# Encoder layer: grouped and memory attention, pooling, gates, output projection

A Trainium2 kernel in Tile, and a series of changes to it. Each change is traced through the code, then its result is given.

The first phase normalises and transposes 512-token blocks, multiplies them by weight groups of up to 384 columns as hi/lo pairs, and stores queries, keys, values, pooled channels and gates in DRAM scratch. The second phase opens new pools and walks 688 slots, one 128-key chunk each: 34 slots per 128-token tile of the long sequence, which comes first, and 18 per tile of the short one. `scores` and `exp` run `LEAD` = 4 pieces ahead of the chunks, `values` runs `LAG` = 2 slots behind, and `later` and `fill` defer gates, mixing and the output projection. `manual_schedule` keeps the code order on PE, Activation, DVE and Pool, while the DMAs on `nc.sync` are not in its list. Buffer slots of each tag and generated semaphores order everything across engines.

## The inputs

The reference program's inputs, by name, type and shape:

~~~text
x_prompt: float32 [1, 1024, 1024]
x_sample: float32 [1, 2048, 1024]
mem_prompt: float32 [1, 256, 1024]
mem_sample: float32 [1, 256, 1024]
norm_pre: float32 [1, 1024]
norm_post: float32 [1, 1024]
w_in: float32 [1, 1024, 2304]
pool_w: float32 [1, 4, 64, 64]
pool_scale: float32 [1, 256]
q_norm: float32 [1, 64]
k_norm: float32 [1, 64]
mem_norm: float32 [1, 1024]
w_mem_kv: float32 [1, 1024, 512]
w_out: float32 [1, 1024, 1024]
~~~

## The kernel

This version passes the check below.

~~~python
from contextlib import ExitStack
import concourse.bass as bass
import concourse.tile as tile
from concourse import mybir
from concourse.masks import make_identity
F32 = mybir.dt.float32
F32R = mybir.dt.float32r
AF = mybir.ActivationFunctionType
ALU = mybir.AluOpType
AX = mybir.AxisListType
PSUM = bass.MemoryType.PSUM
DRAM = bass.MemoryType.DRAM
D = 1024
NC = D // 128
EPS = 1e-6
NMEM = 256
SEQS = (("prompt", 1024), ("sample", 2048))
WINDOWS = (2, 4, 8, 16)
def encoder(ctx, tc, I, O):
    nc = tc.nc
    dram = ctx.enter_context(tc.tile_pool(name="scratch", bufs=1, space=DRAM))
    def scratch(name, shape):
        return dram.tile(shape, F32, name=name, tag=name)
    blocks = [(s, b) for s, (_, T) in enumerate(SEQS) for b in range(T // 512)]
    DQ = {}
    DQX = {}
    DG = {}
    for s, b in blocks:
        for t in range(4 * b, 4 * b + 4):
            for g in range(2):
                DQ[s, t, g] = scratch(f"dq{s}_{t}_{g}", [2, 64, 2, 2, 128])
        DQX[s, b] = scratch(f"dqx{s}_{b}", [2, 64, 4, 2, 2, 128])
        for kind in range(4):
            DG[s, b, kind] = scratch(f"dg{s}_{b}_{kind}", [128, 4, 2, 128])
    DP = [scratch(f"dp{s}", [128, 2, T]) for s, (_, T) in enumerate(SEQS)]
    DK = [scratch(f"dk{s}", [2, 2, 64, T]) for s, (_, T) in enumerate(SEQS)]
    DV = [scratch(f"dv{s}", [2, 128, T // 128, 128]) for s, (_, T) in enumerate(SEQS)]
    DKM = scratch("dkm", [2, 64, 4, 2, NMEM])
    DVM = [scratch(f"dvm{s}", [128, 2, 4, 128]) for s in range(2)]
    const = ctx.enter_context(tc.tile_pool(name="const", bufs=1))
    ident = const.tile([128, 128], F32, name="ident")
    make_identity(nc, ident)
    mhalf = const.tile([128, 8], F32, name="mhalf")
    nc.vector.memset(mhalf, -0.5)
    def rsqrt(pool, ss, n, count, tag):
        r = pool.tile([128, n], F32, name="rs", tag=tag)
        nc.vector.tensor_scalar(out=r, in0=ss, scalar1=1.0 / count, scalar2=EPS,
                                op0=ALU.mult, op1=ALU.add)
        nc.gpsimd.tensor_tensor(out=r, in0=r, in1=mhalf[:, 0:n], op=ALU.pow)
        return r
    def split(hi, lo, src):
        nc.scalar.copy(out=hi, in_=src)
        nc.vector.tensor_tensor(out=lo, in0=src, in1=hi.bitcast(F32), op=ALU.subtract)
    with ExitStack() as p1:
        one = p1.enter_context(tc.tile_pool(name="p1one", bufs=1))
        two = p1.enter_context(tc.tile_pool(name="p1two", bufs=2))
        psz = p1.enter_context(tc.tile_pool(name="psz", bufs=4, space=PSUM))
        pst = p1.enter_context(tc.tile_pool(name="pst", bufs=2, space=PSUM))
        SB = [("mem", 0, 1, 0)] + [("tok", s, 2, 2 * i) for s, (_, T) in enumerate(SEQS)
                                   for i in range(T // 1024)]
        def rows(sb, blk, i):
            kind, s, _, b0 = SB[sb]
            if kind == "mem":
                return I[("mem_prompt", "mem_sample")[i // 2]][0, 128 * (i % 2):128 * (i % 2) + 128]
            t = 512 * (b0 + blk) + 128 * i
            return I[("x_prompt", "x_sample")[s]][0, t:t + 128]
        gains = {}
        def hT_block(sb, blk):
            kind = SB[sb][0]
            if kind not in gains:
                gains[kind] = one.tile([128, D], F32, name="gain", tag="gain")
                src = I["mem_norm" if kind == "mem" else "norm_pre"]
                nc.sync.dma_start(out=gains[kind], in_=src.broadcast_to([128, D]))
            hi = two.tile([128, NC, 512], F32R, name="hT_hi", tag="hT_hi")
            lo = two.tile([128, NC, 512], F32R, name="hT_lo", tag="hT_lo")
            for i in range(4):
                x = two.tile([128, D], F32, name="x", tag="x", bufs=3)
                nc.sync.dma_start(out=x, in_=rows(sb, blk, i))
                junk = one.tile([128, D], mybir.dt.bfloat16, name="junk", tag="junk")
                ss = two.tile([128, 1], F32, name="ss", tag="ss")
                nc.scalar.activation(out=junk, in_=x, func=AF.Square, accum_out=ss)
                r = rsqrt(two, ss, 1, D, "rsx")
                nc.vector.scalar_tensor_tensor(out=x, in0=x, scalar=r[:, 0:1], in1=gains[kind],
                                               op0=ALU.mult, op1=ALU.mult)
                for half in range(2):
                    pt = pst.tile([128, 4, 128], F32, name="pt", tag="pt")
                    for c in range(4):
                        cc = 4 * half + c
                        nc.tensor.transpose(out=pt[:, c], in_=x[:, 128 * cc:128 * cc + 128],
                                            identity=ident)
                    cs = slice(4 * half, 4 * half + 4)
                    split(hi[:, cs, 128 * i:128 * i + 128], lo[:, cs, 128 * i:128 * i + 128], pt)
            return hi, lo
        def weights(src, pieces):
            n = sum(w for _, w in pieces)
            raw = one.tile([128, NC, 384], F32, name="wraw", tag="wraw")
            hi = two.tile([128, NC, 384], F32R, name="w_hi", tag="w_hi")
            lo = two.tile([128, NC, 384], F32R, name="w_lo", tag="w_lo")
            at = 0
            for start, w in pieces:
                nc.sync.dma_start(out=raw[:, :, at:at + w],
                                  in_=src[:, start:start + w].rearrange("(c p) f -> p c f", p=128))
                at += w
            split(hi[:, :, 0:n], lo[:, :, 0:n], raw[:, :, 0:n])
            return hi, lo
        def product(ps, terms):
            n = len(terms)
            for c, (sh, sl, mh, ml) in enumerate(terms):
                nc.tensor.matmul(ps, lhsT=sh, rhs=mh, start=c == 0, stop=False)
                nc.tensor.matmul(ps, lhsT=sh, rhs=ml, start=False, stop=False)
                nc.tensor.matmul(ps, lhsT=sl, rhs=mh, start=False, stop=c == n - 1)
        def natural(hT, w, i, col, width):
            ps = psz.tile([128, 512], F32, name="pz", tag="pz")
            tk = slice(128 * i, 128 * i + 128)
            product(ps[:, 0:width], [(hT[0][:, c, tk], hT[1][:, c, tk],
                                      w[0][:, c, col:col + width], w[1][:, c, col:col + width])
                                     for c in range(NC)])
            return ps[:, 0:width]
        def transposed(hT, w, col):
            ps = psz.tile([128, 512], F32, name="pz", tag="pz")
            f = slice(col, col + 128)
            product(ps, [(w[0][:, c, f], w[1][:, c, f], hT[0][:, c], hT[1][:, c]) for c in range(NC)])
            return ps
        NTT = SEQS[1][1] // 128
        def rope_tables():
            out = []
            raw = [two.tile([128, NTT, 64], F32, name="ropec", tag="ropec", bufs=1),
                   two.tile([128, NTT, 64], F32, name="ropes", tag="ropes", bufs=1)]
            for r, key in zip(raw, ("rope_c", "rope_s")):
                nc.sync.dma_start(out=r, in_=I[key].rearrange("(n p) d -> p n d", p=128))
            for key in ("k_norm", "q_norm"):
                g = one.tile([128, 2, 64], F32, name="hg", tag="hg" + key)
                nc.sync.dma_start(out=g[:, 0], in_=I[key].broadcast_to([128, 64]))
                sw = "p (x h r) -> p x h r"
                for h in range(2):
                    nc.gpsimd.tensor_copy(out=g[:, 1].rearrange(sw, x=2, h=2)[:, :, h],
                                          in_=g[:, 0].rearrange(sw, x=2, h=2)[:, :, 1 - h])
                pair = []
                for j in range(2):
                    if key == "q_norm":
                        t = raw[j]
                    else:
                        t = one.tile([128, NTT, 64], F32, name="ropek", tag=f"ropek{j}")
                    nc.gpsimd.tensor_tensor(out=t, in0=raw[j],
                                            in1=g[:, j:j + 1].broadcast_to([128, NTT, 64]),
                                            op=ALU.mult)
                    pair.append(t)
                out.append(pair)
            return out[1], out[0]
        rope_q, rope_k = rope_tables()
        def norm_rope(ps, parts, tt):
            n = sum(h for h, _ in parts)
            w = 64 * n
            z = two.tile([128, 384], F32, name="z", tag="z")
            sq = two.tile([128, 384], F32, name="sq", tag="sq")
            t1 = two.tile([128, 384], F32, name="t1", tag="t1")
            nc.scalar.copy(out=z[:, 0:w], in_=ps[:, 0:w])
            nc.scalar.activation(out=sq[:, 0:w], in_=ps[:, 0:w], func=AF.Square)
            ss = two.tile([128, 6], F32, name="ssh", tag="ssh")
            nc.vector.tensor_reduce(out=ss[:, 0:n],
                                    in_=sq[:, 0:w].rearrange("p (h d) -> p h d", d=64),
                                    axis=AX.X, op=ALU.add)
            r = rsqrt(two, ss[:, 0:n], n, 64, f"rsh{n}")
            h0 = 0
            for heads, (C, S) in parts:
                cols = slice(64 * h0, 64 * (h0 + heads))
                v3 = "p (h d) -> p h d"
                nc.gpsimd.tensor_tensor(
                    out=t1[:, cols].rearrange(v3, d=64), in0=z[:, cols].rearrange(v3, d=64),
                    in1=C[:, tt:tt + 1].broadcast_to([128, heads, 64]), op=ALU.mult)
                v5 = "p (h x s r) -> p h x s r"
                for s in range(2):
                    nc.gpsimd.tensor_tensor(
                        out=sq[:, cols].rearrange(v5, x=2, s=2, r=16)[:, :, :, s],
                        in0=z[:, cols].rearrange(v5, x=2, s=2, r=16)[:, :, :, 1 - s],
                        in1=S[:, tt:tt + 1].rearrange("p n (x s r) -> p n x s r", x=2, s=2)[:, :, :, s]
                        .broadcast_to([128, heads, 2, 16]), op=ALU.mult)
                h0 += heads
            nc.gpsimd.tensor_tensor(out=t1[:, 0:w], in0=t1[:, 0:w], in1=sq[:, 0:w], op=ALU.add)
            nc.gpsimd.tensor_tensor(
                out=t1[:, 0:w].rearrange("p (h d) -> p h d", d=64),
                in0=t1[:, 0:w].rearrange("p (h d) -> p h d", d=64),
                in1=r.unsqueeze(2).broadcast_to([128, n, 64]), op=ALU.mult)
            return t1
        def heads_transposed(src, npair):
            pt = pst.tile([128, 4, 128], F32, name="ptq", tag="ptq")
            for c in range(npair):
                nc.tensor.transpose(out=pt[:, c], in_=src[:, 128 * c:128 * c + 128], identity=ident)
            o = two.tile([128, 2, 3, 128], F32R, name="qst", tag="qst")
            split(o[:, 0, 0:npair], o[:, 1, 0:npair], pt[:, 0:npair])
            return o
        def store_heads(o, c, dst_hl_d_t, j):
            nc.sync.dma_start(out=dst_hl_d_t.rearrange("hl d t -> d hl t"),
                              in_=o[64 * j:64 * j + 64, :, c].bitcast(F32))
        def group_n0(s, b, hT, w):
            for i in range(4):
                tt = 4 * b + i
                ps = natural(hT, w, i, 0, 384)
                o = heads_transposed(norm_rope(ps, [(6, rope_q)], tt), 3)
                for j in range(2):
                    nc.sync.dma_start(
                        out=DQ[s, tt, 0][:, :, j].rearrange("hl d c t -> d hl c t"),
                        in_=o[64 * j:64 * j + 64, :, 0:2].bitcast(F32))
                    store_heads(o, 2, DQ[s, tt, 1][:, :, j, 0], j)
        def group_n1(s, b, hT, w):
            for i in range(4):
                tt = 4 * b + i
                ps = natural(hT, w, i, 0, 384)
                vst = two.tile([128, 2, 2, 64], F32R, name="vst", tag="vst")
                split(vst[:, :, 0], vst[:, :, 1], ps[:, 256:384].rearrange("p (g d) -> p g d", d=64))
                nc.sync.dma_start(out=DV[s][:, :, tt].rearrange("g p x -> p g x"),
                                  in_=vst.rearrange("p g hl d -> p g (hl d)").bitcast(F32))
                o = heads_transposed(norm_rope(ps, [(2, rope_q), (2, rope_k)], tt), 2)
                for j in range(2):
                    store_heads(o, 0, DQ[s, tt, 1][:, :, j, 1], j)
                    store_heads(o, 1, DK[s][j][:, :, 128 * tt:128 * tt + 128], j)
        pool_state = {}
        def pool_chunk(s, b, c, ps):
            T = SEQS[s][1]
            first, last = b == 0, 512 * (b + 1) == T
            L = 512 + 32
            u = two.tile([128, L], F32, name="u", tag=f"u{c}")
            if first:
                nc.vector.memset(u[:, 0:16], 0.0)
            else:
                nc.vector.tensor_copy(out=u[:, 0:16], in_=pool_state[c][:, 512:528])
            pool_state[c] = u
            nc.scalar.copy(out=u[:, 16:528], in_=ps)
            end = L if last else L - 16
            if last:
                nc.vector.memset(u[:, 528:L], 0.0)
            s2 = one.tile([128, L], F32, name="s2", tag="s2")
            s4 = one.tile([128, L], F32, name="s4", tag="s4")
            sm = one.tile([128, L], F32, name="sm", tag="sm")
            def add(out, a, sh, lo, hi, rows_):
                nc.gpsimd.tensor_tensor(out=out[rows_, lo:hi], in0=a[rows_, lo - sh[0]:hi - sh[0]],
                                        in1=a[rows_, lo + sh[1]:hi + sh[1]], op=ALU.add)
            lo, hi = (16 if first else 8), (528 if last else end - 8)
            every, low, high = slice(0, 128), slice(0, 64), slice(64, 128)
            if c == 0:
                add(sm, u, (1, 0), lo, hi, low)
                add(s2, u, (1, 0), 1, end, high)
                add(sm, s2, (1, 1), lo, hi, high)
            else:
                add(s2, u, (1, 0), 1, end, every)
                add(s4, s2, (1, 1), 2, end - 1, every)
                add(sm, s4, (2, 2), 4, end - 3, every)
                nc.vector.tensor_copy(out=s2[high, 4:end - 3], in_=sm[high, 4:end - 3])
                add(sm, s2, (4, 4), lo, hi, high)
            if first:
                nc.gpsimd.tensor_tensor(out=sm[:, 16:24], in0=sm[:, 16:24],
                                        in1=edge[:, c, 0:8], op=ALU.mult)
            if last:
                nc.gpsimd.tensor_tensor(out=sm[:, 520:528], in0=sm[:, 520:528],
                                        in1=edge[:, c, 8:16], op=ALU.mult)
            nc.vector.scalar_tensor_tensor(out=sm[:, lo:hi], in0=sm[:, lo:hi],
                                           scalar=invw[:, c:c + 1], in1=u[:, lo:hi],
                                           op0=ALU.mult, op1=ALU.subtract)
            at = lo
            while at < hi:
                n = min(512, hi - at)
                pm = psz.tile([128, 512], F32, name="pz", tag="pz")
                nc.tensor.matmul(pm[:, 0:n], lhsT=poolw[:, c], rhs=sm[:, at:at + n],
                                 start=True, stop=True)
                nc.vector.tensor_scalar(out=s4[:, at:at + n], in0=pm[:, 0:n],
                                        scalar1=pscale[:, c:c + 1], scalar2=None, op0=ALU.mult)
                at += n
            t0 = 512 * b - 16
            nc.sync.dma_start(out=DP[s][:, c, t0 + lo:t0 + hi], in_=s4[:, lo:hi])
        def gate_chunk(s, b, kind, c, ps):
            g = two.tile([128, 512], F32, name="gst", tag="gst")
            nc.scalar.activation(out=g, in_=ps, func=AF.Silu)
            nc.sync.dma_start(out=DG[s, b, kind][:, :, c],
                              in_=g.rearrange("p (i t) -> p i t", t=128))
        def qx_chunk(s, b, c, ps):
            o = two.tile([128, 2, 512], F32R, name="qxst", tag="qxst", bufs=1)
            split(o[:, 0], o[:, 1], ps)
            for j in range(2):
                for hl in range(2):
                    nc.sync.dma_start(
                        out=DQX[s, b][hl, :, :, j, c],
                        in_=o[64 * j:64 * j + 64, hl].rearrange("d (i t) -> d i t", t=128).bitcast(F32))
        CH = [(0, pool_chunk, (0,)), (128, pool_chunk, (1,)),
              (256, gate_chunk, (0, 0)), (384, gate_chunk, (0, 1))]
        CH += [(1280 + 128 * c, gate_chunk, (1 + c // 2, c % 2)) for c in range(4)]
        CH += [(1792 + 128 * c, qx_chunk, (c,)) for c in range(2)]
        CH += [(2048 + 128 * c, gate_chunk, (3, c)) for c in range(2)]
        def chunks_group(chunks):
            def run(s, b, hT, w):
                for k, (_, f, args) in enumerate(chunks):
                    f(s, b, *args, transposed(hT, w, 128 * k))
            pieces = []
            for col, _, _ in chunks:
                if pieces and pieces[-1][0] + pieces[-1][1] == col:
                    pieces[-1] = (pieces[-1][0], pieces[-1][1] + 128)
                else:
                    pieces.append((col, 128))
            return pieces, run
        w_in = I["w_in"][0]
        w_mem = I["w_mem_kv"][0]
        tok_groups = [(w_in, [(512, 384)], group_n0), (w_in, [(896, 384)], group_n1)]
        tok_groups += [(w_in, *chunks_group(CH[k:k + 3])) for k in range(0, 12, 3)]
        def mem_k(s, b, hT, w):
            for c in range(2):
                ps = transposed(hT, w, 128 * c)
                o = two.tile([128, 2, 512], F32R, name="qxst", tag="qxst", bufs=1)
                split(o[:, 0], o[:, 1], ps)
                for j in range(2):
                    nc.sync.dma_start(
                        out=DKM[:, :, 2 * c + j].rearrange("hl d s m -> d hl (s m)"),
                        in_=o[64 * j:64 * j + 64].bitcast(F32))
        def mem_v(s, b, hT, w):
            for i in range(4):
                ps = natural(hT, w, i, 0, 256).rearrange("p (h d) -> p h d", d=64)
                vst = two.tile([128, 4, 2, 64], F32R, name="vmst", tag="vmst", bufs=1)
                split(vst[:, :, 0], vst[:, :, 1], ps)
                nc.sync.dma_start(out=DVM[i // 2][:, i % 2],
                                  in_=vst.rearrange("p h hl d -> p h (hl d)").bitcast(F32))
        mem_groups = [(w_mem, [(0, 256)], mem_k), (w_mem, [(256, 256)], mem_v)]
        cur = [hT_block(0, 0)]
        nxt_w = weights(w_mem, mem_groups[0][1])
        poolw = one.tile([128, 2, 128], F32, name="poolw")
        nc.vector.memset(poolw, 0.0)
        pscale = one.tile([128, 2], F32, name="pscale")
        invw = one.tile([128, 2], F32, name="invw")
        edge = one.tile([128, 2, 16], F32, name="edge")
        nc.sync.dma_start(out=edge, in_=I["pool_edge"])
        for g in range(4):
            p = slice(64 * (g % 2), 64 * (g % 2) + 64)
            nc.sync.dma_start(out=poolw[p, g // 2, 64 * (g % 2):64 * (g % 2) + 64],
                              in_=I["pool_w"][0, g])
            nc.vector.memset(invw[p, g // 2:g // 2 + 1], 1.0 / WINDOWS[g])
        nc.sync.dma_start(out=pscale, in_=I["pool_scale"][0].rearrange("(c p) -> p c", p=128))
        for sb, (kind, s, nb, b0) in enumerate(SB):
            groups = mem_groups if kind == "mem" else tok_groups
            nxt = []
            for gi, (src, pieces, run) in enumerate(groups):
                w = nxt_w
                if gi + 1 < len(groups):
                    nxt_w = weights(groups[gi + 1][0], groups[gi + 1][1])
                elif sb + 1 < len(SB):
                    nxt_w = weights(tok_groups[0][0], tok_groups[0][1])
                final = gi + 1 == len(groups)
                for blk in range(nb):
                    if kind == "mem" and gi == 0 and blk == 0:
                        nxt.append(hT_block(sb + 1, 0))
                    run(s, b0 + blk, cur[blk], w)
                    if final and sb + 1 < len(SB) and len(nxt) < SB[sb + 1][2]:
                        nxt.append(hT_block(sb + 1, len(nxt)))
            cur = nxt
    with ExitStack() as p2:
        one = p2.enter_context(tc.tile_pool(name="p2one", bufs=1))
        two = p2.enter_context(tc.tile_pool(name="p2two", bufs=2))
        pss = p2.enter_context(tc.tile_pool(name="pss", bufs=2, space=PSUM))
        pst = p2.enter_context(tc.tile_pool(name="pst2", bufs=2, space=PSUM))
        psa = p2.enter_context(tc.tile_pool(name="psa", bufs=1, space=PSUM))
        pso = p2.enter_context(tc.tile_pool(name="pso", bufs=1, space=PSUM))
        K, V = {}, {}
        def load_K(s, kind):
            if kind == 2:
                k = one.tile([128, 4, NMEM], F32R, name="KM", tag="KM")
                nc.sync.dma_start(out=k.bitcast(F32),
                                  in_=DKM[:, :, :, s].rearrange("hl d h m -> (hl d) h m"))
            else:
                k = one.tile([128, 2048], F32R, name="K", tag=f"K{kind}")
                kd = DK[s][kind].rearrange("hl d t -> (hl d) t")
                for a in range(0, SEQS[s][1], 1024):
                    nc.sync.dma_start(out=k[:, a:a + 1024].bitcast(F32), in_=kd[:, a:a + 1024])
            K[s, kind] = k
        def load_V(s, kind):
            if kind == 2:
                v = one.tile([128, 2, 4, 128], F32R, name="VM", tag="VM")
                nc.sync.dma_start(out=v.bitcast(F32), in_=DVM[s])
            else:
                v = one.tile([128, 16, 128], F32R, name="V", tag=f"V{kind}")
                for a in range(0, SEQS[s][1] // 128, 8):
                    nc.sync.dma_start(out=v[:, a:a + 8].bitcast(F32), in_=DV[s][kind][:, a:a + 8])
            V[s, kind] = v
        npost = one.tile([128, D], F32, name="npost")
        nc.sync.dma_start(out=npost, in_=I["norm_post"].broadcast_to([128, D]))
        wo_hi = one.tile([128, NC, D], F32R, name="wo_hi")
        wo_lo = one.tile([128, NC, D], F32R, name="wo_lo")
        def load_w_out(c):
            raw = two.tile([128, D], F32, name="y", tag="y", bufs=1)
            nc.sync.dma_start(out=raw, in_=I["w_out"][0, 128 * c:128 * c + 128])
            split(wo_hi[:, c], wo_lo[:, c], raw)
        class Group:
            def __init__(self, s, t, kind):
                self.s, self.t, self.kind = s, t, kind
                self.parts = 1 if kind == 2 else SEQS[s][1] // 1024
                self.chunks = 2 if kind == 2 else 8
                self.pieces = 1 if kind == 2 else 4
                self.P, self.T = {}, {}
            def load(self):
                s, t = self.s, self.t
                if (s, self.kind) not in K:
                    load_K(s, self.kind)
                self.qa = two.tile([128, 2, 2, 128], F32R, name="qa", tag="qa")
                self.qb = two.tile([64, 2, 2, 128], F32R, name="qb", tag="qb")
                src = DQX[s, t // 4][:, :, t % 4] if self.kind == 2 else DQ[s, t, self.kind]
                for h in range(2):
                    nc.sync.dma_start(out=self.qa[64 * h:64 * h + 64].bitcast(F32), in_=src[0])
                nc.sync.dma_start(out=self.qb.bitcast(F32), in_=src[1])
                self.nb = two.tile([128, 4, 2], F32, name="nb", tag="nb", bufs=4)
                self.zs = two.tile([128, 4, 2], F32, name="zs", tag="zs", bufs=4)
            def load_late(self):
                s, t = self.s, self.t
                if (s, self.kind) not in V:
                    load_V(s, self.kind)
                self.gate = two.tile([128, 2, 128], F32, name="gate", tag="gate")
                nc.sync.dma_start(out=self.gate, in_=DG[s, t // 4, 1 + self.kind][:, t % 4])
            def scores(self, a, h):
                S = pss.tile([128, 1024], F32, name="S", tag="S")
                k = K[self.s, self.kind]
                def qk(o, h, k):
                    nc.tensor.matmul(o, lhsT=self.qa[:, h % 2, h // 2], rhs=k, start=True, stop=False)
                    nc.tensor.matmul(o, lhsT=self.qb[:, h % 2, h // 2], rhs=k[0:64], start=False, stop=True)
                if self.kind == 2:
                    for g in range(4):
                        qk(S[:, 256 * g:256 * g + 256], g, k[:, g])
                    nb, Sv = self.nb[:, :, 0], S.rearrange("p (h k) -> p h k", h=4)
                else:
                    for b in range(2):
                        at = 1024 * a + 512 * b
                        qk(S[:, 512 * b:512 * b + 512], h, k[:, at:at + 512])
                    nb, Sv = self.nb[:, h, a:a + 1], S
                nc.vector.tensor_reduce(out=nb, in_=Sv, axis=AX.X, op=ALU.max)
                nc.vector.tensor_scalar(out=nb, in0=nb, scalar1=-0.125, scalar2=None, op0=ALU.mult)
                self.S = S
            def exp(self, a, h):
                P = two.tile([128, 1024], F32, name="P", tag="P", bufs=8)
                w = NMEM if self.kind == 2 else 1024
                for g in range(4) if self.kind == 2 else (h,):
                    k = slice(g * w, g * w + w) if self.kind == 2 else slice(0, w)
                    nc.scalar.activation(out=P[:, k], in_=self.S[:, k], func=AF.Exp, scale=0.125,
                                         bias=self.nb[:, g, a:a + 1], accum_out=self.zs[:, g, a:a + 1])
                    self.P[a, g] = P[:, k]
            def weights_T(self, a, k):
                pt = pst.tile([128, 512], F32, name="pt2", tag="pt2")
                for h in range(4):
                    nc.tensor.transpose(out=pt[:, 128 * h:128 * h + 128],
                                        in_=self.P[a, h][:, 128 * k:128 * k + 128], identity=ident)
                hi = two.tile([128, 512], F32R, name="pT_hi", tag="pT_hi", bufs=3)
                lo = two.tile([128, 512], F32R, name="pT_lo", tag="pT_lo", bufs=3)
                split(hi, lo, pt)
                self.T[a, k] = hi, lo
            def values(self, a, k):
                if k == 0:
                    self.acc = psa.tile([128, 512], F32, name="acc", tag="acc")
                acc, last = self.acc, self.chunks - 1
                v = V[self.s, self.kind]
                for x, P in enumerate(self.T.pop((a, k))):
                    if self.kind < 2:
                        nc.tensor.matmul(acc, lhsT=v[:, 8 * a + k], rhs=P, start=(k, x) == (0, 0),
                                         stop=(k, x) == (last, 1))
                        continue
                    for h in range(4):
                        c = slice(128 * h, 128 * h + 128)
                        nc.tensor.matmul(acc[:, c], lhsT=v[:, k, h], rhs=P[:, c],
                                         start=(k, x, h) == (0, 0, 0), stop=(k, x, h) == (last, 1, 3))
            def sums_out(self, a):
                if a == 0:
                    self.o = two.tile([128, 2, 2, 128], F32, name="o", tag="o")
                t0 = two.tile([64, 512], F32, name="tmp0", tag="tmp0", bufs=1)
                t1 = two.tile([64, 512], F32, name="tmp1", tag="tmp1", bufs=1)
                nc.scalar.copy(out=t0, in_=self.acc[0:64])
                nc.scalar.copy(out=t1, in_=self.acc[64:128])
                v = "d (c j t) -> d c j t"
                for j in range(2):
                    nc.gpsimd.tensor_tensor(out=self.o[64 * j:64 * j + 64, a],
                                            in0=t0.rearrange(v, c=2, j=2)[:, :, j],
                                            in1=t1.rearrange(v, c=2, j=2)[:, :, j], op=ALU.add)
            def weigh(self):
                n = self.parts
                f = two.tile([128, 4, 2], F32, name="f", tag="f")
                rz = two.tile([128, 4], F32, name="rz", tag="rz")
                if n == 2:
                    lowest = two.tile([128, 4], F32, name="lowest", tag="lowest")
                    nc.vector.tensor_tensor(out=lowest, in0=self.nb[:, :, 0], in1=self.nb[:, :, 1], op=ALU.min)
                    nc.vector.tensor_tensor(out=f, in0=lowest.unsqueeze(2).broadcast_to([128, 4, 2]),
                                            in1=self.nb, op=ALU.subtract)
                    nc.scalar.activation(out=f, in_=f, func=AF.Exp)
                    nc.vector.tensor_tensor(out=self.zs, in0=self.zs, in1=f, op=ALU.mult)
                    nc.vector.tensor_tensor(out=rz, in0=self.zs[:, :, 0], in1=self.zs[:, :, 1], op=ALU.add)
                    nc.vector.reciprocal(out=rz, in_=rz)
                else:
                    nc.vector.memset(f, 1.0)
                    nc.vector.reciprocal(out=rz, in_=self.zs[:, :, 0])
                self.zb = two.tile([128, 2, 4, 64], F32, name="zb", tag="zb", bufs=1)
                for a in range(n):
                    nc.gpsimd.tensor_tensor(out=self.zb[:, a], in0=f[:, :, a:a + 1].broadcast_to([128, 4, 64]),
                                            in1=rz.unsqueeze(2).broadcast_to([128, 4, 64]), op=ALU.mult)
            def gates(self):
                n = self.parts
                pb = pst.tile([128, 512], F32, name="pt2", tag="pt2")
                for a in range(n):
                    for c in range(2):
                        at = 256 * a + 128 * c
                        nc.tensor.transpose(out=pb[:, at:at + 128],
                                            in_=self.zb[:, a, 2 * c:2 * c + 2].rearrange("p h d -> p (h d)"),
                                            identity=ident)
                self.gz = two.tile([128, 2, 2, 128], F32, name="gz", tag="gz")
                nc.vector.tensor_tensor(out=self.gz[:, 0:n],
                                        in0=pb[:, 0:256 * n].rearrange("p (a c t) -> p a c t", a=n, c=2),
                                        in1=self.gate.unsqueeze(1).broadcast_to([128, n, 2, 128]), op=ALU.mult)
            def mix_out(self, mix):
                o, c = self.o, 2 + 2 * self.kind
                if self.parts == 2:
                    nc.gpsimd.tensor_tensor(out=o, in0=o, in1=self.gz, op=ALU.mult)
                    store_mix(mix, c, o[:, 0], o[:, 1], ALU.add)
                else:
                    store_mix(mix, c, o[:, 0], self.gz[:, 0], ALU.mult)
        def store_mix(mix, c, a, b, op):
            hi, lo = mix[0][:, c:c + 2], mix[1][:, c:c + 2]
            nc.gpsimd.tensor_tensor(out=hi, in0=a, in1=b, op=op)
            nc.gpsimd.tensor_tensor(out=a, in0=a, in1=b, op=op)
            nc.gpsimd.tensor_tensor(out=lo, in0=a, in1=hi.bitcast(F32), op=ALU.subtract)
        class Output:
            def __init__(self, s, t):
                self.s, self.t = s, t
                self.mix = (two.tile([128, NC, 128], F32R, name="mix_hi", tag="mix_hi"),
                            two.tile([128, NC, 128], F32R, name="mix_lo", tag="mix_lo"))
                self.pg = pg = two.tile([128, 2, 128], F32, name="pg", tag="pg", bufs=1)
                self.pp = pp = two.tile([128, 2, 128], F32, name="pp", tag="pp", bufs=1)
                nc.sync.dma_start(out=pg, in_=DG[s, t // 4, 0][:, t % 4])
                nc.sync.dma_start(out=pp, in_=DP[s][:, :, 128 * t:128 * t + 128])
            def pool(self):
                store_mix(self.mix, 0, self.pp, self.pg, ALU.mult)
            def start(self):
                s, t = self.s, self.t
                self.x = two.tile([128, D], F32, name="xr", tag="xr", bufs=1)
                nc.sync.dma_start(out=self.x, in_=I[("x_prompt", "x_sample")[s]][0, 128 * t:128 * t + 128])
                self.y = two.tile([128, D], F32, name="y", tag="y", bufs=1)
                self.ss = two.tile([128, 2], F32, name="ssy", tag="ssy")
            def piece(self, h, c):
                if (h, c) == (0, 0):
                    self.start()
                if c == 0:
                    self.ps = pso.tile([128, 512], F32, name="py", tag="py")
                ps, mix = self.ps, self.mix
                cols = slice(512 * h, 512 * h + 512)
                nc.tensor.matmul(ps, lhsT=mix[0][:, c], rhs=wo_hi[:, c, cols], start=c == 0, stop=False)
                nc.tensor.matmul(ps, lhsT=mix[0][:, c], rhs=wo_lo[:, c, cols], start=False, stop=False)
                nc.tensor.matmul(ps, lhsT=mix[1][:, c], rhs=wo_hi[:, c, cols], start=False,
                                 stop=c == NC - 1)
            def half_out(self, h):
                cols = slice(512 * h, 512 * h + 512)
                junk = one.tile([128, 512], mybir.dt.bfloat16, name="junk2", tag="junk2")
                nc.scalar.copy(out=self.y[:, cols], in_=self.ps)
                nc.scalar.activation(out=junk, in_=self.y[:, cols], func=AF.Square,
                                     accum_out=self.ss[:, h:h + 1])
            def norm(self):
                s1 = two.tile([128, 1], F32, name="s1", tag="s1")
                nc.vector.tensor_tensor(out=s1, in0=self.ss[:, 0:1], in1=self.ss[:, 1:2], op=ALU.add)
                self.r = rsqrt(two, s1, 1, D, "rsy")
            def out(self):
                s, t, x, y = self.s, self.t, self.x, self.y
                nc.vector.scalar_tensor_tensor(out=y, in0=y, scalar=self.r[:, 0:1], in1=npost,
                                               op0=ALU.mult, op1=ALU.mult)
                nc.gpsimd.tensor_tensor(out=x, in0=x, in1=y, op=ALU.add)
                nc.sync.dma_start(out=O[("y_prompt", "y_sample")[s]][0, 128 * t:128 * t + 128], in_=x)
        groups = [Group(s, t, kind) for s in (1, 0) for t in range(SEQS[s][1] // 128) for kind in range(3)]
        chunks = [(g, a, k) for g in groups for a in range(g.parts) for k in range(g.chunks)]
        pieces = [(g, a, h) for g in groups for a in range(g.parts) for h in range(g.pieces)]
        LEAD, LAG = 4, 2
        later = {}
        def at(slot, f, *args):
            later.setdefault(slot, []).append(lambda: f(*args))
        def scores(p):
            g, a, h = pieces[p]
            if (a, h) == (0, 0):
                n = groups.index(g)
                for m in ((0, 1) if n == 0 else (n + 1,)):
                    if m < len(groups):
                        groups[m].load()
            g.scores(a, h)
        groups[0].load_late()
        mixes = {}
        fill = []
        order = {mybir.EngineType.PE, mybir.EngineType.Activation, mybir.EngineType.DVE,
                 mybir.EngineType.Pool}
        with tc.manual_schedule(engines=order):
            for p in range(LEAD):
                scores(p)
                pieces[p][0].exp(*pieces[p][1:])
            for c in range(NC):
                at(2 + 3 * c, load_w_out, c)
            slot = 0
            while slot < len(chunks) + LAG or later or fill:
                p = slot // 2 + LEAD
                if slot % 2 == 0 and p < len(pieces):
                    scores(p)
                if slot < len(chunks):
                    g, a, k = chunks[slot]
                    if (a, k) == (0, 0):
                        n = groups.index(g)
                        if n + 1 < len(groups):
                            groups[n + 1].load_late()
                        if g.kind == 0:
                            mixes[g.s, g.t] = Output(g.s, g.t)
                            at(slot + 6, mixes[g.s, g.t].pool)
                    if k == 0 and a == g.parts - 1:
                        g.weigh()
                        at(slot + (2 if g.kind == 2 else 5), g.gates)
                    g.weights_T(a, k)
                for f in later.pop(slot, ()):
                    f()
                if fill and (slot % 2 == 1 or g.s == 0):
                    y, h, c = fill.pop(0)
                    y.piece(h, c)
                    if c == NC - 1:
                        at(slot + 1, y.half_out, h)
                        if h == 1:
                            at(slot + 2, y.norm)
                            at(slot + 5, y.out)
                if 0 <= slot - LAG < len(chunks):
                    g, a, k = chunks[slot - LAG]
                    g.values(a, k)
                    if k == g.chunks - 1:
                        g.sums_out(a)
                        if a == g.parts - 1:
                            y = mixes[g.s, g.t]
                            at(slot + 1, g.mix_out, y.mix)
                            if g.kind == 2:
                                at(slot + 2, fill.extend, [(y, h, c) for h in range(2) for c in range(NC)])
                if slot % 2 == 1 and p < len(pieces):
                    pieces[p][0].exp(*pieces[p][1:])
                slot += 1
_INS = ("x_prompt", "x_sample", "mem_prompt", "mem_sample", "norm_pre", "norm_post", "w_in", "pool_w",
        "pool_scale", "q_norm", "k_norm", "mem_norm", "w_mem_kv", "w_out")
def _shape_constants():
    import numpy as np
    T = SEQS[1][1]
    freqs = np.power(np.float32(10000.0), -np.arange(16, dtype=np.float32) / np.float32(16))
    t = np.arange(T)
    row = (t // 64).astype(np.float32)[:, None] * freqs
    col = (t % 64).astype(np.float32)[:, None] * freqs
    c = np.concatenate([np.cos(row), np.cos(row), np.cos(col), np.cos(col)], axis=1)
    s = np.concatenate([-np.sin(row), np.sin(row), -np.sin(col), np.sin(col)], axis=1)
    edge = np.ones((128, 2, 16), np.float32)
    for g, w in enumerate(WINDOWS):
        p = slice(64 * (g % 2), 64 * (g % 2) + 64)
        for i in range(8):
            edge[p, g // 2, i] = w / (i + w - w // 2 - max(0, i - w // 2))
            e = i - 8
            edge[p, g // 2, 8 + i] = w / (min(0, e + w - w // 2) - (e - w // 2))
    return {"rope_c": c.astype(np.float32), "rope_s": s.astype(np.float32), "pool_edge": edge}
def kernel(**inputs):
    import numpy as np
    import concourse.bacc as bacc
    from concourse.bass_utils import run_bass_kernel_spmd
    nc = bacc.Bacc("TRN2", target_bir_lowering=False, num_devices=1)
    arrays = {n: np.ascontiguousarray(inputs[n]) for n in _INS}
    arrays.update(_shape_constants())
    I = {n: nc.dram_tensor(n, a.shape, mybir.dt.from_np(a.dtype), kind="ExternalInput").ap()
         for n, a in arrays.items()}
    O = {"y_" + n: nc.dram_tensor("y_" + n, (1, T, D), F32, kind="ExternalOutput").ap() for n, T in SEQS}
    with tile.TileContext(nc, schedule_with_timeline_sim=True) as tc, ExitStack() as ctx:
        encoder(ctx, tc, I, O)
    r = run_bass_kernel_spmd(nc, [arrays], core_ids=[0])
    return tuple(r.results[0]["y_" + n] for n, _ in SEQS)
~~~

## The check

Each version is built for the chip and then run in the instruction-level simulator with its race detector on. The run must end, and the outputs must be finite and agree with the reference within bounds. A version can fail by a data race (a PSUM bank conflict among them), a semaphore race, a deadlock, NaN or inf, wrong values, a read of memory that it has not written, or a refusal by the build. The simulator fills memory that was never written with NaN and refuses most reads of bytes that still belong to an earlier tile. Tile gives a tile its slot at its first write; tiles of one tag take their slots in the order in which the code first writes them, while other ready work may be reordered; a deadlock over slots is found when the kernel is built.

## Change 1, to the kernel above

~~~diff
--- before.py
+++ after.py
@@ -464,7 +464,7 @@
                 t0 = two.tile([64, 512], F32, name="tmp0", tag="tmp0", bufs=1)
                 t1 = two.tile([64, 512], F32, name="tmp1", tag="tmp1", bufs=1)
                 nc.scalar.copy(out=t0, in_=self.acc[0:64])
-                nc.scalar.copy(out=t1, in_=self.acc[64:128])
+                nc.vector.tensor_copy(out=t1, in_=self.acc[64:128])
                 v = "d (c j t) -> d c j t"
                 for j in range(2):
                     nc.gpsimd.tensor_tensor(out=self.o[64 * j:64 * j + 64, a],
@@ -499,7 +499,7 @@
                         nc.tensor.transpose(out=pb[:, at:at + 128],
                                             in_=self.zb[:, a, 2 * c:2 * c + 2].rearrange("p h d -> p (h d)"),
                                             identity=ident)
-                self.gz = two.tile([128, 2, 2, 128], F32, name="gz", tag="gz")
+                self.gz = two.tile([128, 2, 2, 128], F32, name="gz", tag="gz", bufs=1)
                 nc.vector.tensor_tensor(out=self.gz[:, 0:n],
                                         in0=pb[:, 0:256 * n].rearrange("p (a c t) -> p a c t", a=n, c=2),
                                         in1=self.gate.unsqueeze(1).broadcast_to([128, n, 2, 128]), op=ALU.mult)
@@ -520,12 +520,11 @@
                 self.s, self.t = s, t
                 self.mix = (two.tile([128, NC, 128], F32R, name="mix_hi", tag="mix_hi"),
                             two.tile([128, NC, 128], F32R, name="mix_lo", tag="mix_lo"))
-                self.pg = pg = two.tile([128, 2, 128], F32, name="pg", tag="pg", bufs=1)
-                self.pp = pp = two.tile([128, 2, 128], F32, name="pp", tag="pp", bufs=1)
+                pg = two.tile([128, 2, 128], F32, name="pg", tag="pg", bufs=1)
+                pp = two.tile([128, 2, 128], F32, name="pp", tag="pp", bufs=1)
                 nc.sync.dma_start(out=pg, in_=DG[s, t // 4, 0][:, t % 4])
                 nc.sync.dma_start(out=pp, in_=DP[s][:, :, 128 * t:128 * t + 128])
-            def pool(self):
-                store_mix(self.mix, 0, self.pp, self.pg, ALU.mult)
+                store_mix(self.mix, 0, pp, pg, ALU.mult)
             def start(self):
                 s, t = self.s, self.t
                 self.x = two.tile([128, D], F32, name="xr", tag="xr", bufs=1)
@@ -598,14 +597,15 @@
                             groups[n + 1].load_late()
                         if g.kind == 0:
                             mixes[g.s, g.t] = Output(g.s, g.t)
-                            at(slot + 6, mixes[g.s, g.t].pool)
                     if k == 0 and a == g.parts - 1:
                         g.weigh()
                         at(slot + (2 if g.kind == 2 else 5), g.gates)
                     g.weights_T(a, k)
+                if slot % 2 == 1 and p < len(pieces):
+                    pieces[p][0].exp(*pieces[p][1:])
                 for f in later.pop(slot, ()):
                     f()
-                if fill and (slot % 2 == 1 or g.s == 0):
+                if fill and (slot % 2 == 1 or fill[0][0].s == 0):
                     y, h, c = fill.pop(0)
                     y.piece(h, c)
                     if c == NC - 1:
@@ -623,8 +623,6 @@
                             at(slot + 1, g.mix_out, y.mix)
                             if g.kind == 2:
                                 at(slot + 2, fill.extend, [(y, h, c) for h in range(2) for c in range(NC)])
-                if slot % 2 == 1 and p < len(pieces):
-                    pieces[p][0].exp(*pieces[p][1:])
                 slot += 1
 _INS = ("x_prompt", "x_sample", "mem_prompt", "mem_sample", "norm_pre", "norm_post", "w_in", "pool_w",
         "pool_scale", "q_norm", "k_norm", "mem_norm", "w_mem_kv", "w_out")
~~~

The change copies `t1` on the vector engine, gives `gz` one buffer, runs the pool `store_mix` inside `Output.__init__`, moves `exp` earlier, and paces `fill` by its head entry's sequence. Two things are to be checked: whether `gates` can write the single `gz` around the previous `mix_out`, and whether every `mix_hi` slot is released without `piece` depending on Pool work queued behind the `store_mix` awaiting it.

Tiles take 34 slots in sequence 1 and 18 in sequence 0, so sequence 0 starts at slot 544 and its second tile at 562. In slot 562 kind 2's `gates` (appended in 560) precedes kind 1's `mix_out` (appended in 561). The VectorE write of the single `gz` therefore waits for GpSimd to reach that `mix_out`.

Sequence 1's last tile gets its 16 `fill` entries in slot 547. Their head has `s` = 1, so they go on odd slots, 547 to 577. The two `mix_hi` slots hold this tile and sequence 0's first. In slot 562 `Output.__init__` needs the former: `store_mix` waits on GpSimd for the `piece` of slot 577, and `mix_out` is queued behind it.

PE cannot get to 577. `gates` holds one `pt2` buffer until VectorE reads it into `gz`. `weights_T` of slot 563 takes the other, and its `lo` subtraction is queued behind that `gz` write. `weights_T` of slot 564 finds no buffer. PE waits for VectorE, VectorE for GpSimd, and GpSimd for PE.

Verdict: it deadlocks.

Result: the version deadlocked.

~~~text
DeadlockException: Deadlock detected!
Tile pg_18883 (needed by I-18885, InstDMACopy from kernel.py::525) is waiting for a slot of tag 'pg' (without tag= or offset=, a tile's tag is its name) of pool 'p2two' (bufs=1); all of that tag's slots are held by pg_18436.
Tile pp_18884 (needed by I-18886, InstDMACopy from kernel.py::526) is waiting for a slot of tag 'pp' (without tag= or offset=, a tile's tag is its name) of pool 'p2two' (bufs=1); all of that tag's slots are held by pp_18437.
Tile xr_18827 (needed by I-18828, InstDMACopy from kernel.py::531) is waiting for a slot of tag 'xr' (without tag= or offset=, a tile's tag is its name) of pool 'p2two' (bufs=1); all of that tag's slots are held by xr_18100.
[cut]
~~~

## Change 2, to the kernel above

~~~diff
--- before.py
+++ after.py
@@ -612,7 +612,7 @@
                         at(slot + 1, y.half_out, h)
                         if h == 1:
                             at(slot + 2, y.norm)
-                            at(slot + 5, y.out)
+                            at(slot + 6, y.out)
                 if 0 <= slot - LAG < len(chunks):
                     g, a, k = chunks[slot - LAG]
                     g.values(a, k)
~~~

The change schedules `y.out` six slots after the last `piece` of an output instead of five. Two things are to be checked: whether `out` finishes with the single-buffered `y` before the next output's `half_out` must write it, and whether the single-buffered `xr` tile can be handed from `out` to the next `start` without blocking work that `out` depends on.

`y` has one buffer, and after `start` names the tile its first write is the copy in `half_out(0)`. In sequence 1 a tile starting at slot n has its last `piece` in n+67, `norm` in n+69 and `out` now in n+73. The next output's entries go on odd slots from n+71, so its eighth is in n+85 and `half_out(0)` in n+86. In sequence 0 the entries take n+21 to n+36, `out` is in n+42, and the next `half_out(0)` is in n+47. Around the change of sequence, `out` falls in 549 and 568 and the following copies in 555 and 573. Each `out` is queued before the copy that needs its buffer.

`start` asks for `xr` in n+71 or n+39, two or three slots before `out` stores the old tile. That load is a DMA on `nc.sync`, which `order` does not list, so the load waits for its slot while the ready store goes ahead. `piece` and `half_out` read no `xr`, and `out` uses only the old `x`, `y`, `r` and `npost`. `later` keeps the loop alive to the final `out` in slot 712.

Verdict: it passes the check.

Result: the version passed the check.

## Change 3, to the kernel above

~~~diff
--- before.py
+++ after.py
@@ -598,11 +598,12 @@
                             groups[n + 1].load_late()
                         if g.kind == 0:
                             mixes[g.s, g.t] = Output(g.s, g.t)
-                            at(slot + 6, mixes[g.s, g.t].pool)
                     if k == 0 and a == g.parts - 1:
                         g.weigh()
                         at(slot + (2 if g.kind == 2 else 5), g.gates)
                     g.weights_T(a, k)
+                if slot % 2 == 1 and p < len(pieces):
+                    pieces[p][0].exp(*pieces[p][1:])
                 for f in later.pop(slot, ()):
                     f()
                 if fill and (slot % 2 == 1 or g.s == 0):
~~~

The change removes the deferred call of `Output.pool` from the slot loop and adds an `exp` call before the deferred calls on odd slots. Two things are to be checked: whether chunks 0 and 1 of `mix_hi` and `mix_lo` are written before `piece` reads them, and whether the `exp` calls made in each odd slot leave `P`, `zs` and the `P` and `S` slots correct.

`Output.__init__` loads `pg` and `pp` and names the two mix tiles without writing them. `mix_out` stores two chunks from `2 + 2 * self.kind` onward, which over the three kinds covers chunks 2 to 7. Chunks 0 and 1 have one writer, `Output.pool`, and with the `at(slot + 6, ...)` line gone nothing calls it. The first output's entries enter `fill` in slot 37, and `piece(0, 0)` runs there with `lhsT=mix[0][:, c]` and c = 0. The `p2` pools reuse SBUF that the `p1` pools gave back, so those bytes of `mix_hi` still belong to a tile of the first phase, and the read is refused. A chip would multiply the leftover data into the output.

Each odd slot with a piece left now calls `exp` twice for that piece. `S` and `nb` do not change between the calls, and no line clears `zs`, so `accum_out` replaces it with the same sums. `self.P` ends on the second tile. The first has no reader and frees after its activations; seven others are live at most, so eight `P` buffers suffice. The unwritten chunks alone break the version.

Verdict: it reads memory that it has not written, or goes out of bounds.

Result: the version read memory that it had not written, or went out of bounds.

~~~text
RuntimeError: Attempt to read data for sbuf tensor mix_hi_6085 (id: 653) accessed memory that's potentially conflicting with
  - w_lo_5454 (line 98, 
~~~
